# A change to a kernel

A Trainium2 kernel in raw Bass. Each change is traced through the code before it is run; then its result is given, and at the end why.

## The inputs

From the reference program:

~~~python
D_MODEL = 2048
BATCH = 1
SEQ = 256
DEPTH = 1
MLA_HEADS = 8
MLA_NOPE = 128
MLA_ROPE = 64
MLA_V = 128
KV_RANK = 512
ROPE_THETA = 10000.0
MLA_WIDTH = MLA_HEADS * MLA_V
DIFF_HEADS = 8
DIFF_QK = 64
DIFF_V = 2 * DIFF_QK
DIFF_WIDTH = DIFF_HEADS * DIFF_V
Q_BLOCK = 128
EPS = 1e-6
NEG_INF = -1e30
SPLITS = (
    MLA_HEADS * (MLA_NOPE + MLA_ROPE),
    KV_RANK,
    MLA_ROPE,
    DIFF_HEADS * 2 * DIFF_QK,
    DIFF_HEADS * 2 * DIFF_QK,
    DIFF_WIDTH,
    MLA_WIDTH,
    DIFF_WIDTH,
    D_MODEL,
    D_MODEL,
)
IN_WIDTH = sum(SPLITS)
kernel_name = "hybrid_mla_diffattn_gated_block"
_drawn_inputs = setup_inputs
def setup_inputs(seed: int = 0) -> dict:
    key = jax.random.key(seed)
    ks = jax.random.split(key, 20)
    f32 = jnp.float32
    def w(k, shape, fan_in, mult=1.0):
        return jax.random.normal(k, shape, f32) * (mult * fan_in ** -0.5)
    def gain(k, shape):
        return 1.0 + 0.02 * jax.random.normal(k, shape, f32)
    x = jax.random.normal(ks[0], (BATCH, SEQ, D_MODEL), f32)
    c = jax.random.normal(ks[1], (BATCH, D_MODEL), f32)
    positions = jnp.broadcast_to(jnp.arange(SEQ, dtype=jnp.int32)[None, :], (BATCH, SEQ))
    return {
        "x": x,
        "c": c,
        "positions": positions,
        "w_ada": w(ks[2], (DEPTH, D_MODEL, 3 * D_MODEL), D_MODEL, 0.2),
        "b_ada": 0.01 * jax.random.normal(ks[3], (DEPTH, 3 * D_MODEL), f32),
        "g_pre": gain(ks[4], (DEPTH, D_MODEL)),
        "w_in": w(ks[5], (DEPTH, D_MODEL, IN_WIDTH), D_MODEL),
        "g_kv": gain(ks[6], (DEPTH, KV_RANK)),
        "w_ukv": w(ks[7], (DEPTH, KV_RANK, MLA_HEADS * (MLA_NOPE + MLA_V)), KV_RANK),
        "lambda_q1": 0.1 * jax.random.normal(ks[8], (DEPTH, DIFF_QK), f32),
        "lambda_k1": 0.1 * jax.random.normal(ks[9], (DEPTH, DIFF_QK), f32),
        "lambda_q2": 0.1 * jax.random.normal(ks[10], (DEPTH, DIFF_QK), f32),
        "lambda_k2": 0.1 * jax.random.normal(ks[11], (DEPTH, DIFF_QK), f32),
        "g_subln": gain(ks[12], (DEPTH, DIFF_V)),
        "w_o_mla": w(ks[13], (DEPTH, MLA_WIDTH, D_MODEL), MLA_WIDTH),
        "w_o_diff": w(ks[14], (DEPTH, DIFF_WIDTH, D_MODEL), DIFF_WIDTH),
        "w_out": w(ks[15], (DEPTH, D_MODEL, D_MODEL), D_MODEL),
        "g_post": gain(ks[16], (DEPTH, D_MODEL)),
    }
def setup_inputs(seed=0):
    import zlib
    import numpy as np
    out = dict(_drawn_inputs(seed))
    spreads = {}
    factors = {'b_ada': 4.638,
     'g_pre': 8.0,
     'g_kv': 8.0,
     'lambda_q1': 3.606,
     'lambda_k1': 193.784,
     'lambda_q2': 200.0,
     'g_subln': 143.095,
     'g_post': 80.458,
     'lambda_k2': 3.066}
    for name, (base, spread) in spreads.items():
        noise = np.random.default_rng([zlib.crc32(name.encode()), seed]).standard_normal(out[name].shape)
        drawn = base * np.exp(spread * noise) if base else spread * noise
        out[name] = __import__('jax').numpy.asarray(drawn.astype(out[name].dtype))
    for name, factor in factors.items():
        out[name] = (out[name] * factor).astype(out[name].dtype)
    return out
~~~

## The kernel

This version passes the check below. Parts that the changes do not touch are left out, as marked.

~~~python
from contextlib import ExitStack
import math
import concourse.bass as bass
from concourse import mybir
F32 = mybir.dt.float32
F32R = mybir.dt.float32r
BF16 = mybir.dt.bfloat16
I32 = mybir.dt.int32
ALU = mybir.AluOpType
ACT = mybir.ActivationFunctionType
AX_X = mybir.AxisListType.X
P = 128
D = 2048
SEQ = 256
TOK = SEQ // P
KT = D // P
CH = 512
HEADS = 8
NOPE = 128
ROPE = 64
HALF = ROPE // 2
QH = NOPE + ROPE
# ... lines 23 to 31 left out
RING = 4
# ... lines 33 to 45 left out
def make_jobs():
    jobs = [("kr", 0), ("gate", 1), ("vd", 0), ("gate", 2), ("vd", 1), ("gate", 3)]
    jobs += [("ukv", i) for i in range(4)]
    jobs += [("qd", 0), ("qd", 1), ("kd", 0), ("kd", 1)]
    for n in range(4):
        jobs += [("mm", n), ("wom", n)]
    for n in range(4):
        jobs += [("md", n), ("wod", n)]
    jobs += [("wout", n) for n in range(4)]
    return jobs
TURN = "turn"
PERIODS = [
# ... lines 58 to 73 stand in the diff
    EARLY_PAIRS[job] = EARLY_PAIRS.get(job, 0) + len(pairs)
FIRST_ON_PE = {(7, 1)}
POOL_PART = [()] * 8
OUT_PARTS = [(t, slice(c, c + CH)) for t in range(TOK) for c in range(0, D, CH)]
OUT_PARTS[-1:] = [(TOK - 1, slice(c, c + CH // 2)) for c in (D - CH, D - CH // 2)]
LAST_GROUP = 3
PIECES_OF = {"kr": 1, "ukv": 2, "wom": 4, "wod": 4}
def hybrid_block(nc, x, c, positions, w_ada, b_ada, g_pre, w_in, g_kv, w_ukv,
# ... lines 82 to 85 left out
    visit_end = []
    first_part = []
    sum_before = {}
# ... lines 89 to 106 left out
    for a, (kind, n) in enumerate(make_jobs(), start=2):
# ... lines 108 to 113 left out
    NP = len(pieces)
# ... lines 115 to 119 left out
    def early_bank(v):
        return 4 + 2 * (v % 2)
# ... lines 122 to 132 left out
    act_after = {p: [] for p in range(-1, NP)}
    dve_after = {p: [] for p in range(-1, NP)}
    with ExitStack() as ctx:
# ... lines 136 to 155 left out
        w_hi, w_lo = w_both[:, :, 0, :], w_both[:, :, 1, :]
# ... lines 157 to 191 left out
        q_tok = sb("q_tok", [P, TOK, HEADS * QH], F32, r_b)
# ... lines 193 to 206 left out
        stage = sb("stage", [P, TOK, CH], F32)
# ... lines 208 to 218 left out
        ident = sb("ident", [P, P], F32)
# ... lines 220 to 247 left out
        ps = ctx.enter_context(nc.psum_tensor("ps", [P, 8, CH], F32))
        def sem(name):
            return ctx.enter_context(nc.semaphore(name))
        raw_in = [sem(f"raw_in{i}") for i in range(RING)]
        ada_in = [sem(f"ada_in{i}") for i in range(ADA_RING)]
        gate_in = [sem(f"gate_in{i}") for i in range(2)]
        hi_done, lo_done, lo_pool, piece_used = sem("hi_done"), sem("lo_done"), sem("lo_pool"), sem("piece_used")
# ... lines 255 to 264 left out
        ada_used, ada_joined, ada_turned, ada_read, mod_ready = (
            sem("ada_used"), sem("ada_joined"), sem("ada_turned"), sem("ada_read"), sem("mod_ready"))
        gain_base_ready = sem("gain_base_ready")
        h_full_ready, h_hi_ready, h_lo_ready = sem("h_full_ready"), sem("h_hi_ready"), sem("h_lo_ready")
# ... lines 269 to 284 left out
            sem("x_again_in"), sem("out_ready"), sem("out_done"))
        y_made = sem("y_made")
        y_squared = [sem(f"y_squared{t}") for t in range(TOK)]
        yg_ready = sem("yg_ready")
# ... lines 289 to 295 stand in the diff
        block = ctx.enter_context(nc.Block())
        by_dve = [a for a in range(2, 2 + len(make_jobs())) if pieces[start[a]][1] in ("vd", "gate", "wom", "wod")]
        by_act = [a for a in range(2 + len(make_jobs())) if a not in by_dve]
        def dve_reads(kind, n):
            return by_dve.index(acc_of[kind, n]) + 1
        def wait_lo(eng, p):
            if p in POOL_LO:
                eng.wait_ge(lo_pool, POOL_LO.index(p) + 1)
# ... lines 304 to 316 stand in the diff
            elif pieces[start[a]][1] == "wout":
                eng.wait_ge(yg_ready, TOK * (pieces[start[a]][2] + 1))
            else:
                eng.wait_ge(acc_read_act, by_act.index(a) + 1)
        MLA0 = last_piece("ukv", 0) + 6
        DIFF0 = first_piece("mm", 0) + 4
        mla_at = [(MLA0 + 4 * h, MLA0 + 4 * h + 4, MLA0 + 4 * h + 6, MLA0 + 4 * h + 8) for h in range(HEADS)]
        diff_at = [(DIFF0 + 5 * h, DIFF0 + 5 * h + 5, DIFF0 + 5 * h + 7, DIFF0 + 5 * h + 10) for h in range(HEADS)]
        G_QN, G_CKV, G_QR, G_KR, G_KN, G_D = 0, 4, 6, 8, 9, 13
# ... lines 326 to 328 left out
        def group_bank(g):
            return 4 + g % 4 if g < G_KN else 5
        turn_at = {j: place for place, j in sum_before.items()}
        ada_after = {}
# ... lines 333 to 339 stand in the diff
        def turn_visits(j):
# ... lines 341 to 346 stand in the diff
        acc_of_group = lambda j: ada_acc if j % 2 == 0 else ada_acc2
        ada_slot = lambda n: ada_rings[n % ADA_RING // 4][:, n % 4, :, :, :]
        GATE0 = first_piece("ukv", 2) + 2
        gate_row_at = [GATE0 + r * 5 // 8 for r in range(4 * KT)]
# ... lines 351 to 353 left out
        for r, place in enumerate(gate_row_at):
            gate_rows_on.setdefault(place, []).append(r)
        POST0 = first_piece("mm", 0) + 14
        @block.sync
        def _(sp):
            for t in range(TOK):
                sp.dma_start(x_tok[:, t, :], x[0, t * P:(t + 1) * P, :]).then_inc(x_in[t], 16)
            def load_ada(j, q):
                n = j * (KT // 2) + q
                if n >= ADA_RING:
                    sp.wait_ge(ada_used, n - ADA_RING + 1)
# ... lines 365 to 395 left out
            def load_piece(p, kind, n, i):
                if p >= RING:
                    wait_lo(sp, p - RING)
                dst = w_raw[:, p % RING, :]
                dst = dst.rearrange("p (t n) -> p t n", n=ROPE if kind == "kr" else CH)
                sp.dma_start(dst, piece_source(kind, n, i)).then_inc(raw_in[p % RING], 16)
# ... lines 402 to 404 left out
            for p, (a, kind, n, i, first, last) in enumerate(pieces):
# ... lines 406 to 423 left out
                if kind == "wout" and n >= 1 and i % 2 == 0 and n < 3:
                    part = (n - 1) * 4 + i // 2
                    t, half = part // 4, slice(part % 4 * CH, (part % 4 + 1) * CH)
                    sp.wait_ge(piece_used, last_piece("md", 3) + 1)
                    sp.dma_start(x_again[:, t, half], x[0, t * P:(t + 1) * P, half]).then_inc(x_again_in, 16)
            for k, (t, part) in enumerate(OUT_PARTS):
                sp.wait_ge(out_ready, k + 1)
                sp.dma_start(out[0, t * P:(t + 1) * P, part], yg[:, t, part]).then_inc(out_done, 16)
            sp.wait_ge(out_done, 16 * len(OUT_PARTS))
        @block.gpsimd
        def _(pool):
            nc.gpsimd.memset(ident[:, :], 0.0).then_inc(pool_step, 1)
# ... lines 436 to 446 left out
            def inverse_root(k, need, count, width):
                pool.wait_ge(need, count)
                nc.gpsimd.tensor_scalar(variance[:, k, :], sumsq[:, k, :], 1.0 / width, EPS,
                                        ALU.mult, ALU.add).then_inc(var_ready, 1)
# ... lines 451 to 453 left out
            for t in range(TOK):
                pool.wait_ge(x_sq, t + 1)
                nc.gpsimd.tensor_scalar(variance[:, R_X, t:t + 1], sumsq[:, R_X, t:t + 1], 1.0 / D, EPS,
                                        ALU.mult, ALU.add).then_inc(x_var, 1)
# ... lines 458 to 476 left out
            def head_root(h):
# ... lines 478 to 480 left out
                nc.gpsimd.tensor_scalar(variance[:, k, :], sumsq[:, k, :], 1.0 / P, EPS * SQ_SCALE ** 2,
                                        ALU.mult, ALU.add).then_inc(var_ready, 1)
# ... lines 483 to 491 left out
            for t in range(TOK):
                pool.wait_ge(y_sums, 1)
                pool.wait_ge(y_squared[t], 4)
                nc.gpsimd.tensor_scalar(variance[:, R_Y, t:t + 1], y_sq[:, t, 3:4], 1.0 / D, sumsq[:, R_Y, t:t + 1],
                                        ALU.mult, ALU.add).then_inc(var_ready, 1)
# ... lines 497 to 500 left out
        def act_copy_group(g, dst):
            def run(eng):
                eng.wait_ge(tr_made, g + 1)
                act.copy(dst, ps[:, group_bank(g), 0:dst_size(dst)]).then_inc(tr_copied, 1)
# ... lines 505 to 515 left out
        def act_read(a, body):
            def run(eng):
                eng.wait_ge(piece_used, end[a] + 1)
                body(eng, banks(a)).then_inc(acc_read_act, 1)
            return run
        def read_q(n):
            def body(eng, b):
                eng.wait_ge(ada_used, (KT // 2) ** 2)
# ... lines 524 to 527 left out
        def square_ckv(eng):
            wait_visit(eng, LAST_VISIT["ckv", 0])
            eng.wait_ge(h_hi_ready, KT // 2 - 1)
            for t in range(TOK):
                ins = act.activation(act_junk[:, t, :], stage[:, t, :], ACT.Square, accum_out=sumsq[:, R_CKV, t:t + 1])
            ins.then_inc(ckv_sq, 1)
        def read_kr(eng, b):
            return act.copy(kr_raw[:, :], ps[:, b, 0:SEQ])
        def act_silu(n):
            def run(eng):
                if n == 0:
                    wait_all_visits(eng)
                    eng.wait_ge(ada_used, (KT // 2) ** 2)
                else:
                    eng.wait_ge(acc_read_dve, dve_reads("gate", n))
                act.activation(silu_gate[:, n // 2, :, n % 2 * CH:(n % 2 + 1) * CH], gate_part_sum[:, n, :, :],
                               ACT.Silu).then_inc(silu_ready, 1)
            return run
        def part_sum(job):
            kind, n = job
# ... lines 548 to 555 stand in the diff
                if n >= 2:
                    eng.wait_ge(tr_made, G_KN + n - 1)
                else:
                    eng.wait_ge(tr_made, G_CKV + 2)
                for t in range(TOK):
                    both = ps[:, b + t, :].rearrange("p (h w d) -> p h w d", h=2, w=2)
                    act.copy(stage[:, t, (n % 2) * 256:(n % 2) * 256 + 256].rearrange("p (h d) -> p h d", h=2),
                             both[:, :, 0, :])
                    ins = act.copy(v_mla[:, t, 2 * n:2 * n + 2, :], both[:, :, 1, :])
# ... lines 565 to 613 left out
        def act_copy_probs(m):
            def run(eng):
                eng.wait_ge(pT_made, m + 1)
                if m >= 1:
                    eng.wait_ge(pv_done, m)
                act.copy(probsT[:, :], ps[:, 6, 0:KEYS]).then_inc(pT_copied, 1)
            return run
        def act_o_hi(m):
            def run(eng):
                eng.wait_ge(oT_made, m + 1)
                scale = 1.0 if m < HEADS else cols[:, NVEC:NVEC + 1]
                act.activation(o_hi[:, m, :], ps[:, 7, SEQ:2 * SEQ], ACT.Copy, scale=scale).then_inc(o_hi_ready, 1)
            return run
        def act_gate_row(n):
            def run(eng):
                rows = slice(n * P // 4, (n + 1) * P // 4)
                eng.wait_ge(gate_summed, n + 1)
                act.copy(gate_rows[rows, :], ps[rows, 6, :]).then_inc(gate_copied, 1)
            return run
        def act_m_hi(n):
            def run(eng):
                eng.wait_ge(mT_made, n + 1)
                act.copy(m_hi[:, 4 * n:4 * n + 4, :], ps[:, 4:6, :]).then_inc(m_hi_ready, 1)
            return run
        def read_y(n):
            def body(eng):
                b = banks(acc_of["wout", n])
                for t in range(TOK):
                    if t == 0:
                        eng.wait_ge(y_made, n + 1)
                    else:
                        eng.wait_ge(piece_used, end[acc_of["wout", n]] + 1)
# ... lines 646 to 649 left out
        act_junk = sb("act_junk", [P, TOK, CH], F32, r_o_hi)
        def sin_cos(eng):
            eng.wait_ge(angles_ready, 1)
            act.activation(sin[:, :, :].rearrange("p t i -> p (t i)"), angle[:, 3, :], ACT.Sin)
            act.activation(cos[:, :, :].rearrange("p t i -> p (t i)"), angle[:, 4, :], ACT.Sin).then_inc(cossin_ready, 1)
        act_after[PH1 - 1].append(sin_cos)
        for n in range(2):
# ... lines 657 to 664 stand in the diff
        for n in range(4):
            act_after[last_piece("ukv", n) + 3].append(act_read(acc_of["ukv", n], read_ukv(n)))
        for k, (kind, n) in enumerate((("qd", 0), ("qd", 1), ("kd", 0), ("kd", 1))):
            act_after[last_piece(kind, n) + 3].append(act_read(acc_of[kind, n], read_qk(k)))
        for h in range(HEADS):
            s, t, v, g = mla_at[h]
            act_after[s + 5].append(act_exps(h))
            act_after[t + 4].append(act_copy_probs(h))
            act_after[g + 4].append(act_o_hi(h))
            s, t, v, g = diff_at[h]
            act_after[s + 6].append(act_exps(HEADS + h))
            act_after[t + 4].append(act_copy_probs(HEADS + h))
            act_after[g + 4].append(act_o_hi(HEADS + h))
        for n in range(4):
            act_after[last_piece("mm", n) + 5].append(act_read(acc_of["mm", n], read_sigmoid(n)))
# ... lines 680 to 691 left out
        for k, (kind, n) in enumerate((("qd", 0), ("qd", 1), ("kd", 0), ("kd", 1))):
            for g in range(2):
                group_at[G_D + 2 * k + g] = (last_piece(kind, n) + 2 + 2 * g, last_piece(kind, n) + 5 + 2 * g)
        for g in range(N_GROUPS):
            at_pe, at_act = group_at[g]
            if g < G_CKV:
                dst = qnT[:, 2 * g:2 * g + 2, :]
            elif G_QR <= g < G_KR:
                dst = qrT[:, 2 * (g - G_QR):2 * (g - G_QR) + 2, :]
# ... lines 701 to 707 left out
            elif g < G_D:
                dst = knT[:, 2 * (g - G_KN):2 * (g - G_KN) + 2, :]
            else:
                k = g - G_D
                dst = (qdT if k < 4 else kdT)[:, 2 * (k % 4):2 * (k % 4) + 2, :]
# ... lines 713 to 718 left out
        def _(eng):
# ... lines 720 to 740 left out
            def sum_mod(j):
# ... lines 742 to 745 left out
                ins.then_inc(ada_read, 1)
            def make_h(j):
                eng.wait_ge(ada_read, j)
# ... lines 749 to 762 left out
                else:
                    eng.wait_ge(h_lo_ready, j - 1)
# ... lines 765 to 769 left out
            for p, (a, kind, n, i, first, last) in enumerate(pieces):
                eng.wait_ge(raw_in[p % RING], 16 * (p // RING + 1))
                if p >= RING:
                    eng.wait_ge(piece_used, p - RING + 1)
                if kind == "kr":
                    act.copy(kr_half(p, 0), kr_raw_piece(p)).then_inc(hi_done, 1)
                else:
                    act.copy(w_hi[:, p % RING, :], w_raw[:, p % RING, :]).then_inc(hi_done, 1)
                for work in act_after[p]:
                    work(eng)
                if p == 0:
                    make_first_h()
                if p in h_after:
# ... lines 783 to 788 stand in the diff
            steps[0] += 1
            ins.then_inc(dve_step, 1)
            eng.wait_ge(dve_step, steps[0])
        def dve_rope(t, src, dst, heads):
            def run(eng):
                c_ = cos[:, t:t + 1, :].to_broadcast([P, heads, HALF])
                s_ = sin[:, t:t + 1, :].to_broadcast([P, heads, HALF])
                a, b = rot_a[:, 0:heads, :], rot_b[:, 0:heads, :]
                x1, x2 = src[:, :, 0:HALF], src[:, :, HALF:ROPE]
                dve.tensor_tensor(a, x1, c_, ALU.mult)
                link(eng, dve.tensor_tensor(b, x2, s_, ALU.mult))
                link(eng, dve.tensor_tensor(dst[:, :, 0:HALF], a, b, ALU.subtract))
                dve.tensor_tensor(a, x2, c_, ALU.mult)
                link(eng, dve.tensor_tensor(b, x1, s_, ALU.mult))
                link(eng, dve.tensor_tensor(dst[:, :, HALF:ROPE], a, b, ALU.add))
            return run
        def q_rope(t):
            def run(eng):
                if t == 0:
                    eng.wait_ge(acc_read_act, 2)
                    wait_visit(eng, LAST_VISIT["q", 2])
                    eng.wait_ge(cossin_ready, 1)
                src = q_tok[:, t, :].rearrange("p (h d) -> p h d", d=QH)[:, :, NOPE:QH]
                dve_rope(t, src, qr_tok[:, t, :, :], HEADS)(eng)
            return run
        def join_kr(eng):
# ... lines 815 to 818 left out
            dve.tensor_tensor(kr_tok[:, :, :], kr_tok[:, :, :], parts[:, :, 0, :], ALU.add).then_inc(kr_ready, 1)
# ... lines 820 to 846 left out
        def mla_max(h):
            def run(eng):
                eng.wait_ge(scores_ready, h + 1)
                diagonal = ps[:, 4, 0:2 * SEQ].rearrange("p (b n) -> p b n", b=2)[:, :, 0:P]
                link(eng, dve.tensor_tensor(diagonal, diagonal, causal[:, :].unsqueeze(1).to_broadcast([P, 2, P]), ALU.add))
                dve.reduce_max(maxes[:, h % 2, 0:1], ps[:, 4, 0:P], AX_X)
                link(eng, dve.reduce_max(maxes[:, h % 2, 1:2], ps[:, 4, P:KEYS], AX_X))
                if h >= 2:
                    eng.wait_ge(exps_done, h - 1)
# ... lines 856 to 875 stand in the diff
                eng.wait_ge(piece_used, end[a] + 1)
                wait_all_visits(eng)
                part = part_sum(job)
                dst = part if job[0] == "gate" else v_diff[:, :, job[1] * CH:(job[1] + 1) * CH]
                dve.tensor_tensor(dst, part, ps[:, banks(a):banks(a) + TOK, :], ALU.add).then_inc(acc_read_dve, 1)
            return run
        def mla_out(h):
            def run(eng):
                eng.wait_ge(pv_done, h + 1)
                link(eng, dve.reciprocal(recip[:, h % 2, 0:2], sums[:, h % 2, 0:2]))
                if h == 0:
                    eng.wait_ge(silu_ready, 4)
                if h >= 1:
                    eng.wait_ge(oT_made, h)
                for t in range(TOK):
                    ins = dve.scalar_tensor_tensor(
                        out=o_gated[:, t, :], in0=ps[:, 7, t * P:(t + 1) * P], scalar=recip[:, h % 2, t:t + 1],
                        in1=silu_gate[:, 0, t, h * P:(h + 1) * P], op0=ALU.mult, op1=ALU.mult)
                ins.then_inc(o_gated_ready, 1)
            return run
        def dve_o_lo(m):
            def run(eng):
                src = ps[:, 7, SEQ:2 * SEQ]
                eng.wait_ge(o_hi_ready, m + 1)
                if m < HEADS:
                    ins = dve.tensor_tensor(o_lo[:, m, :], src, o_hi[:, m, :].bitcast(F32), ALU.subtract)
                else:
                    ins = dve.scalar_tensor_tensor(out=o_lo[:, m, :], in0=src, scalar=cols[:, NVEC:NVEC + 1],
                                                   in1=o_hi[:, m, :].bitcast(F32), op0=ALU.mult, op1=ALU.subtract)
                ins.then_inc(o_lo_ready, 1)
            return run
        def diff_scores(h):
            m = HEADS + h
            def run(eng):
                if m % 2 == h % 2 and m >= 2:
                    eng.wait_ge(pT_made, m - 1)
                eng.wait_ge(scores_ready, m + 1)
                dst = probs[:, m % 2, :, :]
                link(eng, dve.scalar_tensor_tensor(
                    out=dst, in0=dist[:, :].unsqueeze(1).to_broadcast([P, 2, KEYS]),
                    scalar=-SLOPES[h] / DIFF_SCALE, in1=ps[:, 4:6, 0:KEYS], op0=ALU.mult, op1=ALU.add))
                dve.tensor_reduce(maxes[:, m % 2, 0:2], dst[:, :, 0:P], AX_X, ALU.max).then_inc(scores_read, 1)
                link(eng, dve.tensor_reduce(maxes[:, m % 2, 2:4], dst[:, :, P:KEYS], AX_X, ALU.max))
                by_map = lambda x: x[:, m % 2, :].rearrange("p (b w) -> p b w", w=2)
                dve.scalar_tensor_tensor(out=by_map(neg_max), in0=by_map(maxes), scalar=-DIFF_SCALE,
                                         in1=first_shift.unsqueeze(1).to_broadcast([P, 2, 2]),
                                         op0=ALU.mult, op1=ALU.add).then_inc(max_ready, 1)
# ... lines 923 to 925 left out
            def run(eng):
                eng.wait_ge(exps_done, m + 1)
                link(eng, dve.reciprocal(recip[:, m % 2, :], sums[:, m % 2, :]))
                by_map = lambda x, w: x[:, m % 2, :].rearrange("p (b w) -> p b w", w=2)[:, :, w]
                dve.tensor_scalar(first_scale[:, m % 2, 0, :], by_map(recip, 0), SQ_SCALE, None, ALU.mult)
                dve.tensor_copy(first_scale[:, m % 2, 1, :], by_map(recip, 0))
                link(eng, dve.scalar_tensor_tensor(out=ratio[:, m % 2, :], in0=by_map(recip, 1), scalar=neg_lam[:, 0:1],
                                                   in1=by_map(sums, 0), op0=ALU.mult, op1=ALU.mult))
                for b, (lo, hi) in enumerate(((0, P), (P, KEYS))):
                    ins = dve.scalar_tensor_tensor(
                        out=probs[:, m % 2, 0, lo:hi], in0=probs[:, m % 2, 1, lo:hi], scalar=ratio[:, m % 2, b:b + 1],
                        in1=probs[:, m % 2, 0, lo:hi], op0=ALU.mult, op1=ALU.add)
                ins.then_inc(weights_ready, 1)
            return run
        def head_squares(h):
            def run(eng):
                eng.wait_ge(pv_done, HEADS + h + 1)
                for t in range(TOK):
                    ins = dve.tensor_scalar(tmp[:, t * P:(t + 1) * P], ps[:, 7, t * P:(t + 1) * P],
                                            first_scale[:, h % 2, 0, t:t + 1], SQ_CLAMP, ALU.mult, ALU.min)
                link(eng, ins)
                for t in range(TOK):
                    part = tmp[:, t * P:(t + 1) * P]
                    ins = dve.scalar_tensor_tensor(out=tmp[:, SEQ + t * P:SEQ + (t + 1) * P], in0=part, scalar=-SQ_CLAMP,
                                                   in1=part, op0=ALU.max, op1=ALU.mult,
                                                   accum_out=sumsq[:, R_HEAD + h, t:t + 1])
                ins.then_inc(head_sq, 1)
            return run
        def diff_out(h):
            def run(eng):
                eng.wait_ge(rstd_ready, R_HEAD + h)
                eng.wait_ge(oT_made, HEADS + h)
                for t in range(TOK):
                    ins = dve.scalar_tensor_tensor(
                        out=o_gated[:, t, :], in0=ps[:, 7, t * P:(t + 1) * P], scalar=rstd[:, R_HEAD + h, t:t + 1],
                        in1=silu_gate[:, 1, t, h * P:(h + 1) * P], op0=ALU.mult, op1=ALU.mult)
                ins.then_inc(o_gated_ready, 1)
            return run
        def merge_mla(n):
            def run(eng):
                a = acc_of["wom", n]
                eng.wait_ge(piece_used, end[a] + 1)
                eng.wait_ge(acc_read_act, by_act.index(acc_of["mm", n]) + 1)
                for t in range(TOK):
                    ins = dve.tensor_tensor(merged[:, t, n * CH:(n + 1) * CH], ps[:, banks(a) + t, :],
                                            stage[:, t, :], ALU.mult)
                ins.then_inc(acc_read_dve, 1)
            return run
        def merge_diff(n):
            def run(eng):
                a = acc_of["wod", n]
                eng.wait_ge(piece_used, end[a] + 1)
                eng.wait_ge(acc_read_act, by_act.index(acc_of["md", n]) + 1)
                for t in range(TOK):
                    link(eng, dve.tensor_tensor(stage[:, t, :], ps[:, banks(a) + t, :], stage[:, t, :], ALU.mult))
                    part = merged[:, t, n * CH:(n + 1) * CH]
                    link(eng, dve.tensor_tensor(part, part, stage[:, t, :], ALU.add))
                dve.memset(gain_tmp[:, 0:1], 0.0).then_inc(acc_read_dve, 1)
            return run
        def dve_m_lo(n):
            def run(eng):
                eng.wait_ge(m_hi_ready, n + 1)
                dve.tensor_tensor(m_lo[:, 4 * n:4 * n + 4, :].rearrange("p (b k) s -> p b (k s)", b=2), ps[:, 4:6, :],
                                  m_hi[:, 4 * n:4 * n + 4, :].rearrange("p (b k) s -> p b (k s)", b=2).bitcast(F32),
                                  ALU.subtract).then_inc(m_lo_ready, 1)
            return run
        def add_rows(eng, acc, src, cc, fresh, last, signal):
            if fresh:
                ins = dve.tensor_scalar(acc, src, cc, None, ALU.mult)
            else:
                eng.wait_ge(*last)
# ... lines 997 to 999 left out
            def run(eng):
                n, k, t = r // KT, r // 2, r % 2
                eng.wait_ge(gate_in[k % 2], 16 * (k // 2 + 1))
                if r == 0:
                    eng.wait_ge(ada_turned, KT // 2)
                if r % KT == 0 and n >= 2:
                    eng.wait_ge(gate_summed, n - 1)
                add_rows(eng, ada_acc[:, n % 2, :], gate_ring[:, k % 2, t * CH:(t + 1) * CH],
                         cols[:, V_C + r % KT:V_C + r % KT + 1], r % KT == 0, (gate_used, r), gate_used)
            return run
        def gate_finish(eng):
            eng.wait_ge(gate_copied, 4)
            eng.wait_ge(bias_in, 16 * 8)
            link(eng, dve.tensor_tensor(gate_rows[:, :], gate_rows[:, :], bias_gain[:, 0, :], ALU.add))
            dve.tensor_tensor(gate_rows[:, :], gate_rows[:, :], bias_gain[:, 1, :], ALU.mult).then_inc(gg_ready, 1)
        def y_gain(n, tiles):
            def run(eng):
                a = acc_of["wout", n]
                if n == 0:
                    eng.wait_ge(post_in, 16 * 16)
                    eng.wait_ge(piece_used, last_piece("md", 3) + 1)
                for t in tiles:
                    eng.wait_ge(y_squared[t], n + 1)
                    ins = dve.tensor_tensor(yg[:, t, n * CH:(n + 1) * CH], ps[:, banks(a) + t, :],
# ... lines 1024 to 1031 stand in the diff
                dve_after[end[a] + 2].append(add_late(job))
        dve_after[PH1 + 4].append(scale_ckv)
        dve_after[PH1 + 5].append(q_rope(0))
        dve_after[PH1 + 5].append(join_kr)
        dve_after[PH1 + 6].append(q_rope(1))
        dve_after[PH1 + 7].append(kr_rope)
        dve_after[group_at[G_CKV][1]].append(dve_ckv_lo)
        for h in range(HEADS):
            s, t, v, g = mla_at[h]
            dve_after[s + 4].append(mla_max(h))
            dve_after[v + 4].append(mla_out(h))
            dve_after[g + 4].append(dve_o_lo(h))
            s, t, v, g = diff_at[h]
            dve_after[g + 4].append(dve_o_lo(HEADS + h))
            dve_after[v + 4].append(head_squares(h))
# ... lines 1047 to 1061 left out
        def _(eng):
            def ada_part(j, q):
# ... lines 1064 to 1067 left out
                acc = acc_of_group(j)
                joined = q == KT // 2 - 1
                if joined:
                    eng.wait_ge(ada_odd, n)
                    eng.wait_ge(ada_used, n)
                    dve.tensor_tensor(acc[:, 0, :], acc[:, 0, :], acc[:, 1, :], ALU.add).then_inc(ada_joined, 1)
# ... lines 1074 to 1093 left out
            def first_mod():
# ... lines 1095 to 1097 left out
                dve.tensor_tensor(mod_gain[:, 0:2], mod_gain[:, 0:2], cols[:, V_SCALE:V_SCALE + 2],
                                  ALU.add).then_inc(mod_first, 1)
            def make_first_h_lo():
# ... lines 1101 to 1103 left out
                for k in range(2):
                    dve.tensor_scalar(full[k], xnT[:, k, :], mod_gain[:, k:k + 1], mod_shift[:, k:k + 1], ALU.mult,
                                      ALU.add).then_inc(h_first_full, 1)
# ... lines 1107 to 1110 left out
            def make_h_lo(j):
                eng.wait_ge(h_full_ready, j)
                dve.tensor_tensor(h_lo[:, 2 * j:2 * j + 2, :].rearrange("p k s -> p (k s)"), stage[:, 0, :],
                                  h_hi[:, 2 * j:2 * j + 2, :].rearrange("p k s -> p (k s)").bitcast(F32),
                                  ALU.subtract).then_inc(h_lo_ready, 1)
# ... lines 1116 to 1147 left out
            def mix_products():
# ... lines 1149 to 1151 left out
                dve.tensor_reduce(lam_dot[:, :], lam_prod[:, :, :], AX_X, ALU.add).then_inc(lam_dots, 1)
# ... lines 1153 to 1172 left out
            def make_diag(t):
                eng.wait_ge(x_root, t + 1)
                dve.tensor_scalar(x_diag[:, t, :], ident[:, :], rstd[:, R_X, t:t + 1], None, ALU.mult).then_inc(diag_ready, 1)
# ... lines 1176 to 1188 left out
            for p, (a, kind, n, i, first, last) in enumerate(pieces):
# ... lines 1190 to 1201 left out
                elif p not in POOL_LO:
                    dve.tensor_tensor(w_lo[:, p % RING, :], w_raw[:, p % RING, :],
                                      w_hi[:, p % RING, :].bitcast(F32), ALU.subtract).then_inc(lo_done, 1)
# ... lines 1205 to 1222 left out
            dve.tensor_scalar(sumsq[:, R_Y, :], sumsq[:, R_Y, :], 1.0 / D, EPS, ALU.mult, ALU.add).then_inc(y_sums, 1)
            for t in range(TOK):
# ... lines 1225 to 1227 left out
                for tile, part in OUT_PARTS:
                    if tile == t:
                        dve.scalar_tensor_tensor(out=yg[:, t, part], in0=yg[:, t, part], scalar=rstd[:, R_Y, t:t + 1],
                                                 in1=x_again[:, t, part], op0=ALU.mult,
                                                 op1=ALU.add).then_inc(out_ready, 1)
        @block.tensor
        def _(pe):
            mm = nc.tensor.matmul
            tr = nc.tensor.transpose
            def turn_ada(j):
                pe.wait_ge(ada_used, (j + 1) * (KT // 2))
                if j >= 2:
                    pe.wait_ge(ada_read, j - 1)
                if turn_visits(j) >= 2:
# ... lines 1242 to 1248 stand in the diff
                    ins = mm(ps[:, 2, b:b + 1], lhsT=src(b), rhs=cc, start=first and b == 0, stop=False,
                             skip_group_check=True)
                return ins
            def keep_clock(count):
                for i in range(count):
                    mm(ps[:, 3, 0:P], lhsT=x_tok[:, 0, 0:P], rhs=x_diag[:, 0, :], start=True, stop=True)
# ... lines 1255 to 1261 left out
            def first_acc(t, done, first=False):
                pe.wait_ge(done, KT // 2)
                return first_sum(lambda b: ada_acc[:, t, b * P:(b + 1) * P], ones[:, 0:1], first)
            def group(g):
# ... lines 1266 to 1277 left out
                if G_KN <= g < G_D:
                    pe.wait_ge(acc_read_act, by_act.index(acc_of["ukv", g - G_KN]) + 1)
                if g >= G_D:
                    kind, n = (("qd", 0), ("qd", 1), ("kd", 0), ("kd", 1))[(g - G_D) // 2]
                    pe.wait_ge(acc_read_act, by_act.index(acc_of[kind, n]) + 1)
# ... lines 1283 to 1308 left out
            def mla_scores(h):
# ... lines 1310 to 1312 left out
                for t, (lo, keys) in enumerate(((0, P), (P, SEQ))):
                    q = slice(t * P, (t + 1) * P)
                    mm(ps[:, 4, lo:lo + keys], lhsT=qnT[:, h, q], rhs=knT[:, h, 0:keys], start=t == 0, stop=False,
                       skip_group_check=True)
# ... lines 1317 to 1344 left out
            def values(m):
# ... lines 1346 to 1349 left out
                if m == HEADS:
                    pe.wait_ge(acc_read_dve, dve_reads("vd", 1))
# ... lines 1352 to 1355 left out
                mm(ps[:, 7, P:2 * P], lhsT=probsT[:, 2 * P:3 * P], rhs=v(1), start=False, stop=True).then_inc(pv_done, 1)
# ... lines 1357 to 1372 left out
            def gate_sum(n):
# ... lines 1374 to 1378 left out
                turned = sum(at[1] <= gate_sum_at[n] for at in mla_at + diff_at)
                if turned:
                    pe.wait_ge(pT_copied, turned)
                mm(ps[:, 6, :], lhsT=ones[:, :], rhs=ada_acc[:, n % 2, :], start=True, stop=True).then_inc(gate_summed, 1)
            def turn_kr():
                pe.wait_ge(acc_read_act, by_act.index(acc_of["kr", 0]) + 1)
# ... lines 1385 to 1404 left out
            tr(ps[:, 7, 0:NVEC], vec_rows[0:NVEC, :], ident[0:NVEC, 0:NVEC]).then_inc(cols_T, 1)
            pe.wait_ge(cols_ready, 1)
            for g in range(KT // 2):
# ... lines 1408 to 1412 left out
                for b in range(4):
                    ins = mm(ps[:, bank, b * P:(b + 1) * P], lhsT=x_tok[:, t, (k + b) * P:(k + b + 1) * P],
# ... lines 1415 to 1420 left out
            first_acc(0, ada_used).then_inc(ada_turned, 1)
            keep_clock(6)
            for p, (a, kind, n, i, first, last) in enumerate(pieces[:NP - LAST_GROUP]):
                if p in sum_before:
                    turn_ada(sum_before[p])
                if p == 0:
                    pe.wait_ge(xT_copied, KT // 2)
                if kind == "early" and first:
# ... lines 1429 to 1435 stand in the diff
                if kind == "wom" and n == 0 and first:
                    pe.wait_ge(o_lo_ready, HEADS)
                if kind == "wod" and n == 0 and first:
                    pe.wait_ge(o_lo_ready, 2 * HEADS)
                if kind == "wout" and n == 0:
                    pe.wait_ge(m_lo_ready, i // 2 + 1)
                if first and a is not None and a >= 2:
# ... lines 1443 to 1448 left out
                b0 = early_bank(n) if kind == "early" else banks(a)
                wide, tiles = CH, 2
                s_hi, s_lo = {"ukv": (ckvT_hi, ckvT_lo), "wom": (o_hi, o_lo), "wod": (o_hi, o_lo),
                              "wout": (m_hi, m_lo)}.get(kind, (h_hi, h_lo))
                if kind == "kr":
                    o = ps[:, b0, 0:SEQ]
                    for k in range(KT):
                        both = kr_slot(p)[:, k * P:(k + 1) * P]
                        mm(o, lhsT=both, rhs=h_hi[:, k, :], start=k == 0, stop=False)
                        ins = mm(o, lhsT=both, rhs=h_lo[:, k, :], start=False, stop=k == KT - 1)
                    tiles = 0
# ... lines 1460 to 1465 stand in the diff
                            pe.wait_ge(h_first_hi, r + 1)
                        elif r == 0:
                            pe.wait_ge(h_hi_ready, i)
                    elif r == 0:
# ... lines 1470 to 1476 stand in the diff
                    elif r == 0:
# ... lines 1478 to 1493 stand in the diff
                for work in pe_after[p]:
                    work()
            tail = list(range(NP - LAST_GROUP, NP))
            b0 = banks(pieces[-1][0])
            for t in range(TOK):
                q = slice(t * P, (t + 1) * P)
                for p in tail:
                    wait_lo(pe, p)
                    for r in range(2):
                        k = 2 * pieces[p][3] + r
                        hi, lo = (w[:, p % RING, r * CH:(r + 1) * CH] for w in (w_hi, w_lo))
                        mm(ps[:, b0 + t, :], lhsT=m_hi[:, k, q], rhs=hi, start=False, stop=False)
                        mm(ps[:, b0 + t, :], lhsT=m_hi[:, k, q], rhs=lo, start=False, stop=False)
                        ins = mm(ps[:, b0 + t, :], lhsT=m_lo[:, k, q], rhs=hi, start=False, stop=p == NP - 1 and r == 1)
                    if t == TOK - 1:
                        ins.then_inc(piece_used, 1)
# ... lines 1510 to 1530 left out
~~~

## The check

Each version is built for the chip and then run in the instruction-level simulator with its race detector on. The run must end, and the outputs must be finite and agree with the reference within bounds. A version can fail by a data race, a semaphore race, a deadlock, NaN or inf, wrong values, a read of memory that it has not written, or a refusal by the build. The simulator fills memory that was never written with NaN and refuses most reads of bytes that still belong to an earlier tile.

## Change 1, to the kernel above

~~~diff
--- before.py
+++ after.py
@@ -58,16 +58,16 @@
     [(("vd", 0), (0,)), (("vd", 1), (0,)), 0, (("gate", 0), (0,)), (("gate", 1), (0,)), (("gate", 2), (0,)), TURN, 1,
      (("q", 2), (0,))],
     [(("ckv", 0), (0, 1)), 0, (("gate", 3), (0, 1)), (("vd", 0), (1,)), TURN, 1, (("vd", 1), (1,))],
-    [(("gate", 0), (1, 2)), 0, (("gate", 1), (1, 2)), TURN, 1, (("gate", 2), (1, 2))],
-    [(("vd", 0), (2, 3)), 0, (("vd", 1), (2, 3)), TURN, 1, (("q", 2), (1, 2, 3))],
-    [(("ckv", 0), (2, 3, 4)), 0, (("gate", 3), (2, 3, 4)), TURN, 1, (("gate", 0), (3, 4))],
+    [(("gate", 0), (1, 2)), 0, (("q", 2), (1,)), (("gate", 1), (1, 2)), TURN, 1, (("gate", 2), (1, 2))],
+    [(("vd", 0), (2, 3)), 0, (("vd", 1), (2, 3)), TURN, 1, (("gate", 3), (2, 3))],
+    [(("ckv", 0), (2, 3, 4)), 0, (("q", 2), (2, 3, 4)), TURN, 1, (("gate", 0), (3, 4))],
     [(("gate", 1), (3, 4, 5)), 0, (("gate", 2), (3, 4, 5)), TURN, 1, (("vd", 0), (4, 5))],
-    [(("vd", 1), (4, 5, 6)), 0, (("q", 2), (4, 5, 6)), TURN, 1, (("gate", 0), (5, 6))],
-    [(("ckv", 0), (5, 6, 7)), 0, (("q", 2), (7,)), 1, (("gate", 0), (7,))],
+    [(("vd", 1), (4, 5, 6)), 0, (("gate", 3), (4, 5)), TURN, 1, (("gate", 0), (5, 6))],
+    [(("ckv", 0), (5, 6, 7)), 0, (("q", 2), (5, 6, 7)), 1, (("gate", 0), (7,))],
 ]
 VISITS = [(j, *step) for j, period in enumerate(PERIODS) for step in period if isinstance(step, tuple)]
 OPENING = [v for v, visit in enumerate(VISITS) if visit[1] not in [w[1] for w in VISITS[:v]]]
-ADDING = [v for v in range(len(VISITS)) if v not in OPENING]
+SEEDED = [v for v in range(len(VISITS)) if v not in OPENING]
 LAST_VISIT = {visit[1]: v for v, visit in enumerate(VISITS)}
 EARLY_PAIRS = {}
 for _, job, pairs in VISITS:
@@ -289,7 +289,7 @@
         y_root = sem("y_root")
         y_sums, root_ready, head_root_ready = sem("y_sums"), sem("root_ready"), sem("head_root_ready")
         silu_ready = sem("silu_ready")
-        early_copied, early_added = sem("early_copied"), sem("early_added")
+        early_copied, early_seeded = sem("early_copied"), sem("early_seeded")
         kr_turned, kr_split, kr_ready = sem("kr_turned"), sem("kr_split"), sem("kr_ready")
         ada_odd = sem("ada_odd")
         dve_step, pool_step = sem("dve_step"), sem("pool_step")
@@ -304,13 +304,9 @@
             else:
                 eng.wait_ge(lo_done, p + 1 - sum(b < p for b in POOL_LO))
         def wait_visit(eng, v):
-            if v in OPENING:
-                eng.wait_ge(early_copied, OPENING.index(v) + 1)
-            else:
-                eng.wait_ge(early_added, ADDING.index(v) + 1)
+            eng.wait_ge(early_copied, v + 1)
         def wait_all_visits(eng):
-            eng.wait_ge(early_copied, len(OPENING))
-            eng.wait_ge(early_added, len(ADDING))
+            eng.wait_ge(early_copied, len(VISITS))
         def wait_acc_read(eng, a):
             if a in by_dve:
                 eng.wait_ge(acc_read_dve, by_dve.index(a) + 1)
@@ -333,7 +329,7 @@
         for j in range(1, KT // 2):
             begin = turn_at.get(j - 1, 0)
             for q in range(KT // 2):
-                place = min(q, turn_at[1] - 1) if j == 1 else begin + q * (turn_at[j] - begin) // (KT // 2)
+                place = min(q + 1, turn_at[1] - 1) if j == 1 else begin + q * (turn_at[j] - begin) // (KT // 2)
                 ada_after.setdefault(place, []).append((j, q))
         h_after = {place + 2: j for place, j in sum_before.items()}
         h_lo_before = {place + 3: j for place, j in sum_before.items()}
@@ -341,6 +337,9 @@
             return sum(end < turn_at[j] for end in visit_end)
         def turn_bank(j):
             return early_bank(turn_visits(j))
+        turned_for = {turn_visits(j): place for j, place in turn_at.items()}
+        seed_at = {v: turned_for[v] + 1 if v in turned_for else visit_end[v - 2] + 2 for v in SEEDED}
+        seed_order = sorted(SEEDED, key=lambda v: (seed_at[v], v in turned_for))
         first_use = {}
         for p in range(PH1):
             first_use.setdefault(pieces[p][3], p)
@@ -548,8 +547,25 @@
             return {"gate": gate_part_sum[:, n, :, :], "vd": vd_part[:, n % 2, :, :], "ckv": ckv_part[:, :, :], "q": q_part[:, :, :]}[kind]
         def act_early(v):
             def run(eng):
+                job = VISITS[v][1]
                 eng.wait_ge(piece_used, visit_end[v] + 1)
-                act.copy(part_sum(VISITS[v][1]), ps[:, early_bank(v):early_bank(v) + TOK, :]).then_inc(early_copied, 1)
+                dst = part_sum(job)
+                if v == LAST_VISIT["ckv", 0]:
+                    eng.wait_ge(h_lo_ready, KT // 2 - 1)
+                    dst = stage[:, :, :]
+                if v == LAST_VISIT["q", 2]:
+                    eng.wait_ge(ada_used, (KT // 2) ** 2)
+                    dst = q_tok[:, :, 2 * CH:3 * CH]
+                act.copy(dst, ps[:, early_bank(v):early_bank(v) + TOK, :]).then_inc(early_copied, 1)
+            return run
+        def act_seed(v):
+            def run(eng):
+                turned = [j for j in turn_at if turn_visits(j) == v]
+                wait_visit(eng, v - 2)
+                if turned:
+                    eng.wait_ge(ada_read, turned[0])
+                wait_visit(eng, max(w for w in range(v) if VISITS[w][1] == VISITS[v][1]))
+                act.copy(ps[:, early_bank(v):early_bank(v) + TOK, :], part_sum(VISITS[v][1])).then_inc(early_seeded, 1)
             return run
         def read_ukv(n):
             def body(eng, b):
@@ -657,8 +673,10 @@
             act_after[PH1 + n].append(act_read(n, read_q(n)))
         act_after[PH1 + 3].append(act_read(acc_of["kr", 0], read_kr))
         act_after[visit_end[LAST_VISIT["ckv", 0]] + 4].append(square_ckv)
-        for v in OPENING:
+        for v in range(len(VISITS)):
             act_after[visit_end[v] + 2].append(act_early(v))
+            if seed_at.get(v + 2) == visit_end[v] + 2:
+                act_after[visit_end[v] + 2].append(act_seed(v + 2))
         act_after[last_piece("gate", 1) + 4].append(act_silu(0))
         for n in (1, 2, 3):
             act_after[last_piece("gate", n) + 4].append(act_silu(n))
@@ -783,6 +801,8 @@
                     make_h(h_after[p])
                 if p - 1 in sum_before:
                     sum_mod(sum_before[p - 1])
+                    if turn_visits(sum_before[p - 1]) in SEEDED:
+                        act_seed(turn_visits(sum_before[p - 1]))(eng)
         dve = nc.vector
         steps = [0]
         def link(eng, ins):
@@ -856,20 +876,6 @@
                 dve.tensor_scalar(neg_max[:, h % 2, 0:2], maxes[:, h % 2, 0:2], -MLA_SCALE, None,
                                   ALU.mult).then_inc(max_ready, 1)
             return run
-        def add_early(v):
-            def run(eng):
-                job = VISITS[v][1]
-                wait_visit(eng, max(w for w in range(v) if VISITS[w][1] == job))
-                eng.wait_ge(piece_used, visit_end[v] + 1)
-                part = dst = part_sum(job)
-                if v == LAST_VISIT["ckv", 0]:
-                    eng.wait_ge(h_lo_ready, KT // 2 - 1)
-                    dst = stage[:, :, :]
-                if v == LAST_VISIT["q", 2]:
-                    eng.wait_ge(ada_used, (KT // 2) ** 2)
-                    dst = q_tok[:, :, 2 * CH:3 * CH]
-                dve.tensor_tensor(dst, part, ps[:, early_bank(v):early_bank(v) + TOK, :], ALU.add).then_inc(early_added, 1)
-            return run
         def add_late(job):
             def run(eng):
                 a = acc_of[job]
@@ -1024,8 +1030,6 @@
                                             post_gain[:, n * CH:(n + 1) * CH], ALU.mult)
                     ins.then_inc(yg_ready, 1)
             return run
-        for v in ADDING:
-            dve_after[visit_end[v] + 2].append(add_early(v))
         for a in by_dve:
             job = pieces[start[a]][1:3]
             if job[0] in ("vd", "gate"):
@@ -1242,7 +1246,8 @@
                     wait_visit(pe, turn_visits(j) - 2)
                 acc = acc_of_group(j)
                 for b in range(4):
-                    ins = tr(ps[:, turn_bank(j), b * P:(b + 1) * P], acc[:, 0, b * P:(b + 1) * P], ident[:, :])
+                    ins = mm(ps[:, turn_bank(j), b * P:(b + 1) * P], lhsT=acc[:, 0, b * P:(b + 1) * P], rhs=ident[:, :],
+                             start=b == 0, stop=b == 3, is_transpose=True, skip_group_check=True)
                 ins.then_inc(ada_turned, 1)
             def first_sum(src, cc, first):
                 for b in range(4):
@@ -1429,7 +1434,9 @@
                     turns = sum(place <= p for place in sum_before)
                     if turns:
                         pe.wait_ge(ada_read, turns)
-                    if n >= 2:
+                    if n in SEEDED:
+                        pe.wait_ge(early_seeded, seed_order.index(n) + 1)
+                    elif n >= 2:
                         wait_visit(pe, n - 2)
                 if kind == "ukv" and n == 0 and first:
                     pe.wait_ge(ckv_lo, 2)
@@ -1460,6 +1467,7 @@
                 order = [(r, t) for r in range(tiles) for t in range(TOK)]
                 if kind == "wout" and last:
                     order.sort(key=lambda rt: rt[1])
+                opening = first and not (kind == "early" and n in SEEDED)
                 for w, r in [(w, r) for w in (w_hi, w_lo) for r in range(tiles)] if opens else ():
                     if w is w_hi:
                         if p == 0:
@@ -1470,7 +1478,8 @@
                         wait_lo(pe, p)
                     for t in range(TOK):
                         mm(ps[:, b0 + t, :], lhsT=h_hi[:, 2 * i + r, t * P:(t + 1) * P],
-                           rhs=w[:, p % RING, r * CH:(r + 1) * CH], start=first and r == 0 and w is w_hi, stop=False)
+                           rhs=w[:, p % RING, r * CH:(r + 1) * CH], start=opening and r == 0 and w is w_hi, stop=False,
+                           skip_group_check=kind == "early")
                 for r in range(tiles if opens else 0):
                     if p == 0:
                         pe.wait_ge(h_first_lo, r + 1)
@@ -1478,16 +1487,18 @@
                         pe.wait_ge(h_lo_ready, i)
                     for t in range(TOK):
                         ins = mm(ps[:, b0 + t, :], lhsT=h_lo[:, 2 * i + r, t * P:(t + 1) * P],
-                                 rhs=w_hi[:, p % RING, r * CH:(r + 1) * CH], start=False, stop=last and r == 1)
+                                 rhs=w_hi[:, p % RING, r * CH:(r + 1) * CH], start=False, stop=last and r == 1,
+                                 skip_group_check=kind == "early")
                 for r, t in () if opens else order:
                     k = 2 * i + r + (HEADS if kind == "wod" else 0)
                     hi = w_hi[:, p % RING, r * wide:(r + 1) * wide]
                     lo = w_lo[:, p % RING, r * wide:(r + 1) * wide]
                     o = ps[:, b0 + t, 0:wide]
                     q = slice(t * P, (t + 1) * P)
-                    mm(o, lhsT=s_hi[:, k, q], rhs=hi, start=first and r == 0, stop=False)
-                    mm(o, lhsT=s_hi[:, k, q], rhs=lo, start=False, stop=False)
-                    ins = mm(o, lhsT=s_lo[:, k, q], rhs=hi, start=False, stop=last and r == tiles - 1)
+                    mm(o, lhsT=s_hi[:, k, q], rhs=hi, start=opening and r == 0, stop=False, skip_group_check=kind == "early")
+                    mm(o, lhsT=s_hi[:, k, q], rhs=lo, start=False, stop=False, skip_group_check=kind == "early")
+                    ins = mm(o, lhsT=s_lo[:, k, q], rhs=hi, start=False, stop=last and r == tiles - 1,
+                             skip_group_check=kind == "early")
                     if kind == "wout" and last and (r, t) == (tiles - 1, 0):
                         ins.then_inc(y_made, 1)
                 ins.then_inc(piece_used, 1)
~~~

### Trace

1. Hunks in order.
 - PERIODS: order of early visits; gate3 gains pair 5, q2 is split as 0 / 1 / 2-4 / 5-7. ADDING becomes SEEDED.
 - Semaphore early_added becomes early_seeded; wait_visit and wait_all_visits use only early_copied.
 - ada_after for j=1 moves one piece later.
 - turned_for, seed_at, seed_order are new.
 - act_early handles every visit, with dst stage for the last ckv and q_tok for the last q2. act_seed is new: part_sum (SBUF) into PSUM banks 4-7.
 - ACT schedule: act_early for all visits, seeds after them or after sum_mod.
 - DVE add_early and its schedule are removed.
 - turn_ada: four `tr` become four `mm(..., is_transpose=True)` with `start=b == 0`.
 - PE: visits in SEEDED wait on early_seeded; `start` uses `opening`; skip_group_check for early matmuls.

2. PERIODS by hand. Visits: v0 vd0, v1 vd1, v2 gate0, v3 gate1, v4 gate2, v5 q2, v6 ckv, v7 gate3, v8 vd0, v9 vd1, v10 gate0, v11 q2, v12 gate1, v13 gate2, v14 vd0, v15 vd1, v16 gate3, v17 ckv, v18 q2, v19 gate0, v20 gate1, v21 gate2, v22 vd0, v23 vd1, v24 gate3, v25 gate0, v26 ckv, v27 q2, v28 gate0. The pairs of q2 are 0, 1, 2-4, 5-7, and of ckv and gate0 also 0 to 7, each once. gate3 holds 0 to 5, so its late part shrinks from three pairs to two. No pair exceeds its period number. OPENING is 0..7, SEEDED 8..28.

3. Piece numbers, taking one piece per pair and per main step. Visit ends: 0,1,3,4,5,7,9,12,13,15,17,19,21,24,26,29,32,35,39,42,45,49,52,55,58,61,64,68,70. Turns stand at pieces 6,14,22,30,40,50,59, for visits 5,9,13,16,19,22,25. PH1 is 71 (was 70), and gate3's late piece fewer restores the numbering from ukv on.

4. Does the PE's count match ACT's seed order? Untured seeds sit at `visit_end[v - 2] + 2`, turned ones at place+1. That gives v8@11, v10@15, v9@15, v11@17, v12@19, v14@23, v13@23, v15@26, v17@31, v16@31, v18@34, and so on to v27@63, v28@66. At piece 15 ACT first runs act_after (early 8, seed 10), then `sum_mod`, then seed 9. The key `(seed_at[v], v in turned_for)` puts v10 before v9 likewise. v9 waits for 3, v10 for 2, v28 for 21. Could a turned visit be seeded twice by `if seed_at.get(v + 2) == visit_end[v] + 2`? v9: 15 against 14; v13: 23/21; v16: 31/28; v19: 41/37; v22: 51/47; v25: 60/57. Never equal.

5. Deadlock? PE at the first piece of a visit waits for a seed ACT issues at seed_at. First pieces: v8 13 (seed 11), v9 15 (15), v10 16 (15), v12 20 (19), v16 31 (31), v25 60 (60), v28 70 (66). seed_at never exceeds the first piece. On reaching piece 15, ACT needs `piece_used` 12 and act_early(8), which needs 14: pieces 0..13. Then sum_mod(2) needs turn_ada(2), issued before piece 14; that turn waits for early_copied 8, produced by act_early(7) at ACT piece 14 after piece 12. All lie behind PE's stop at 15. At 31 and 60 the same comparison holds: act_early covers ends up to 29 and 58, both below the visit's start. No cycle appears in the printed waits.

6. Does the seed survive? The Trainium skill's PSUM page states that ScalarE writes do not touch the written bits and that a matmul without first_mm adds only where the bit is set. For v8 in banks 4 and 5: v6 opened both with start and full 512 columns on 128 partitions, so all bits are set. Every untured seed follows a full visit in the same bank pair. For v9 the turn hits bank 6. With old `tr` calls each starting, only the last block would keep its bits. Now `start=b == 0` clears once; blocks 1-3 find clear bits, overwrite and set them. That page says an fp32 transpose did set the bit. All 512 columns end set; bank 7 keeps v7's bits. The turn for v5 precedes an opening visit, which clears anyway. So the addition is correct.

7. Is the turned transposition still the same value? lhsT=acc block, rhs=ident; the TensorE page's form is in.T @ identity, fp32 in and fp32 PSUM out. Legal operands; b=0 also overwrites. Whether the builder spells the keyword is_transpose is not printed.

8. PSUM collisions and order. seed v follows act_early(v-2) on ACT with `wait_visit(eng, v - 2)`, or after `wait_ge(ada_read, turned[0])`; ada_read counts 1 for j=1, so j=2 means sum_mod(2) has read bank 6. PE writes next only after early_seeded. While seed 10 writes banks 4-5 the turn uses bank 6, a different bank. Closed by those waits.

9. SBUF parts. act_seed reads part_sum after `wait_visit(eng, max(w ...))`: v9 waits for v1, v28 for v25. act_early(28) overwrites gate0's part after piece_used 71, which PE signals after waiting for seed 28. The read-then-write is ordered through PE.

10. stage. act_early(26) at piece 66 writes stage after `h_lo_ready >= 7`; make_h(7) sits at 61 and its low half at 62, so the last DVE reader of `stage[:, 0, :]` is finished. square_ckv at 68 waits for early_copied 27. scale_ckv formerly followed a DVE write; its body is left out. Its presumable use of the ckv root would order it through ckv_sq, which follows that wait, but its lines cannot close this.

11. q_tok. act_early(27) at piece 70 waits `ada_used >= 64`, as read_q prints for its own writes into q_tok. q_rope waits LAST_VISIT q2, now early_copied 28. The overlay layout of r_b is left out.

12. Removed DVE work. add_late and act_silu(0) use wait_all_visits: early_copied 29, reached at ACT piece 72, before add_late of gate1 at 75 and act_silu(0) at 77. No printed line still waits on early_added.

13. ada_after j=1: places 1,2,3,4,5,5,5,5, all before the turn at 6, so ada_used 16 is reachable. The SP side of that schedule is left out.

14. The kr piece and PH1 shift by one; from PH1 to ukv there are now 10 pieces instead of 11. The group positions between them are left out, so a clash there is possible but not shown.

15. Forecast. The riskiest access is the PE accumulation onto a seed in a turned bank; `start=b == 0`, with the preserved bits, closes it. Seed numbering and deadlock also close. Remaining doubt lies in unseen group positions and the stage reader in scale_ckv. A pass is expected.

Verdict before the run: it passes the check (chance of passing: 77 in 100).

### Result

The version passed the check. It also gave the right result on a Trainium2 chip.

## Why change 1 passed

A near version failed with a data race:

~~~text
PsumBankConflict: PSUM bank conflict (core 0): Activation WRITE(ps) and the earlier PE WRITE(ps) both use PSUM bank 6, partitions 0-31, and nothing orders them: the earlier instruction is PE instruction #244 and engine Activation is only synchronized with PE instructions through #229.
Prior Instruction I-4433 :  PE Matmult out=[dt.float32@ps_set+3072:[[4096, 128], [1, 512]]] in=[dt.float32r@w_both_55_set+6144:[[8192, 128], [1, 512]], dt.float32r@h_lo_57_set+512:[[4096, 128], [1, 128]]] start_tensor_calc=False stop_tensor_calc=False tile_size=(128, 128) tile_position=(0, 0) 
[cut]
~~~

From that version to this one:

~~~diff
--- before.py
+++ after.py
@@ -338,4 +338,7 @@
         def turn_bank(j):
             return early_bank(turn_visits(j))
+        turned_for = {turn_visits(j): place for j, place in turn_at.items()}
+        seed_at = {v: turned_for[v] + 1 if v in turned_for else visit_end[v - 2] + 2 for v in SEEDED}
+        seed_order = sorted(SEEDED, key=lambda v: (seed_at[v], v in turned_for))
         first_use = {}
         for p in range(PH1):
@@ -671,11 +674,8 @@
         act_after[PH1 + 3].append(act_read(acc_of["kr", 0], read_kr))
         act_after[visit_end[LAST_VISIT["ckv", 0]] + 4].append(square_ckv)
-        sum_after = {}
         for v in range(len(VISITS)):
             act_after[visit_end[v] + 2].append(act_early(v))
-            then = v + 2
-            if then in SEEDED:
-                turned = [turn_at[j] for j in turn_at if turn_visits(j) == then]
-                (sum_after.setdefault(turned[0], []) if turned else act_after[visit_end[v] + 2]).append(act_seed(then))
+            if seed_at.get(v + 2) == visit_end[v] + 2:
+                act_after[visit_end[v] + 2].append(act_seed(v + 2))
         act_after[last_piece("gate", 1) + 4].append(act_silu(0))
         for n in (1, 2, 3):
@@ -802,6 +802,6 @@
                 if p - 1 in sum_before:
                     sum_mod(sum_before[p - 1])
-                    for work in sum_after.get(p - 1, ()):
-                        work(eng)
+                    if turn_visits(sum_before[p - 1]) in SEEDED:
+                        act_seed(turn_visits(sum_before[p - 1]))(eng)
         dve = nc.vector
         steps = [0]
@@ -1436,5 +1436,5 @@
                         pe.wait_ge(ada_read, turns)
                     if n in SEEDED:
-                        pe.wait_ge(early_seeded, SEEDED.index(n) + 1)
+                        pe.wait_ge(early_seeded, seed_order.index(n) + 1)
                     elif n >= 2:
                         wait_visit(pe, n - 2)
~~~

The easiest place to break is the pairing of ACT's seeds with PE's count. At piece 15 ACT runs `act_after` first, so visit 10 is seeded before visit 9, whose seed follows `sum_mod`. Seeds are therefore not issued in visit order. One counter, `early_seeded`, proves a given seed only if PE's threshold is at least that seed's place in ACT's issue order. This follows from the code. `seed_order = sorted(SEEDED, key=lambda v: (seed_at[v], v in turned_for))` reproduces the order, and `seed_order.index(n) + 1` makes visit 9 wait for 3 and visit 10 for 2.

The near version waited for `SEEDED.index(n) + 1`, which is 2 for visit 9, a count that the seeds of 8 and 10 already meet. PE could then write bank 6 with the seed of 9 unordered: the message's ACT write against PE instruction #244. Its output offset 3072 is 6 × 512, bank 6. `h_lo` offset 512 is pair 1, and `w_both` offset 6144 is ring slot 3. Visit 9 at piece 15 fits. Visits 11 and 13 share these offsets, but 11's count was right and 13 comes later, so visit 9 is the likely pair.

The Trainium skill's PSUM page says such a bank and quadrant conflict is a hardware error on the chip. The near version on a chip: not run.

The trace in hindsight. The forecast was right, and step 4 decided it: its issue order 8, 10, 9 and the counts 3 and 2 are correct.

Step 1 is false in one place: "ada_after for j=1 moves one piece later". With `min(q + 1, turn_at[1] - 1)` and the turn at 6, q = 0 to 4 move from 0–4 to 1–5, while q = 5, 6 and 7 stay at 5.

The step 7 doubt about `is_transpose` is settled: the build accepts it. Steps 10, 11 and 14 rested partly on left-out lines (`scale_ckv`, the `r_b` layout, group positions); the pass shows no fault there in the simulator, and the chip's result was right. The near version's fault, a count taken in visit order, is absent here.

To carry over. When one semaphore counts compute work that an engine issues out of index order, take each waiter's threshold from that engine's issue order, ties within one loop step included, as `seed_order` does here.
